# A change to a kernel

A Trainium2 kernel in raw Bass. Each change is traced through the code before it is run; then its result is given, and at the end why.

## The inputs

From the reference program:

~~~python
D_MODEL = 1024
BATCH = 1
SEQ = 2048
DEPTH = 1
MEM_LEN = 256
N_MIXERS = 2
CHUNK = 64
NORM_EPS = 1e-6
GLA_HEADS = 4
GLA_DK = (D_MODEL // 2) // GLA_HEADS
GLA_DV = D_MODEL // GLA_HEADS
GLA_GATE_RANK = 16
GLA_TAU = 16.0
HGRN_EXPAND = 128
HGRN_HEADS = D_MODEL // HGRN_EXPAND
HGRN_DF = HGRN_EXPAND
HGRN_FDIM = HGRN_HEADS * HGRN_DF
HGRN_DI = D_MODEL // HGRN_HEADS
XA_HEADS = 4
XA_DH = 128
XA_DIM = XA_HEADS * XA_DH
MLP_HIDDEN = 4 * D_MODEL
MIX_OUT_DIM = D_MODEL + XA_DIM
GLA_SPLITS = (GLA_HEADS * GLA_DK, GLA_HEADS * GLA_DK, GLA_HEADS * GLA_DV, GLA_GATE_RANK, D_MODEL, XA_DIM)
HGRN_SPLITS = (HGRN_FDIM, HGRN_FDIM, D_MODEL, D_MODEL, XA_DIM)
GLA_IN_DIM = sum(GLA_SPLITS)
HGRN_IN_DIM = sum(HGRN_SPLITS)
kernel_name = "hybrid_gla_hgrn2_memxattn_sqrelu"
_drawn_inputs = setup_inputs
def setup_inputs(seed: int = 0) -> dict:
    key = jax.random.key(seed)
    ks = jax.random.split(key, 20)
    n_gla = len(range(0, DEPTH, N_MIXERS))
    n_hgrn = len(range(1, DEPTH, N_MIXERS))
    f32 = jnp.float32
    def w(k, shape, fan_in):
        return jax.random.normal(k, shape, f32) * (fan_in ** -0.5)
    def gain(k, shape):
        return 1.0 + 0.02 * jax.random.normal(k, shape, f32)
    return {
        "x": jax.random.normal(ks[0], (BATCH, SEQ, D_MODEL), f32),
        "mem": jax.random.normal(ks[1], (BATCH, MEM_LEN, D_MODEL), f32),
        "norm_mix": gain(ks[2], (DEPTH, D_MODEL)),
        "norm_mem": gain(ks[3], (DEPTH, D_MODEL)),
        "w_kv": w(ks[4], (DEPTH, D_MODEL, 2 * XA_DIM), D_MODEL),
        "w_out": w(ks[5], (DEPTH, MIX_OUT_DIM, D_MODEL), MIX_OUT_DIM),
        "norm_mlp": gain(ks[6], (DEPTH, D_MODEL)),
        "w_up": w(ks[7], (DEPTH, D_MODEL, MLP_HIDDEN), D_MODEL),
        "w_down": w(ks[8], (DEPTH, MLP_HIDDEN, D_MODEL), MLP_HIDDEN),
        "gla_w_in": w(ks[9], (n_gla, D_MODEL, GLA_IN_DIM), D_MODEL),
        "gla_w_gate2": w(ks[10], (n_gla, GLA_GATE_RANK, GLA_HEADS * GLA_DK), GLA_GATE_RANK),
        "gla_b_gate": 0.1 * jax.random.normal(ks[11], (n_gla, GLA_HEADS * GLA_DK), f32),
        "gla_out_gain": gain(ks[12], (n_gla, GLA_DV)),
        "hgrn_w_in": w(ks[13], (n_hgrn, D_MODEL, HGRN_IN_DIM), D_MODEL),
        "hgrn_lower_bounds": 0.1 * jax.random.normal(ks[14], (DEPTH, HGRN_FDIM), f32),
        "hgrn_out_gain": gain(ks[15], (n_hgrn, HGRN_DI)),
        "final_norm": gain(ks[16], (D_MODEL,)),
    }
def setup_inputs(seed=0):
    import zlib
    import numpy as np
    out = dict(_drawn_inputs(seed))
    spreads = {}
    factors = {'norm_mix': 2.81,
     'norm_mem': 8.0,
     'norm_mlp': 9.997,
     'gla_out_gain': 18.874,
     'final_norm': 8.103}
    for name, (base, spread) in spreads.items():
        noise = np.random.default_rng([zlib.crc32(name.encode()), seed]).standard_normal(out[name].shape)
        drawn = base * np.exp(spread * noise) if base else spread * noise
        out[name] = __import__('jax').numpy.asarray(drawn.astype(out[name].dtype))
    for name, factor in factors.items():
        out[name] = (out[name] * factor).astype(out[name].dtype)
    return out
~~~

## The kernel

This version passes the check below. Parts that the changes do not touch are left out, as marked.

~~~python
from contextlib import ExitStack
import numpy as np
import concourse.bass as bass
from concourse import mybir
F32 = mybir.dt.float32
F32R = mybir.dt.float32r
BF16 = mybir.dt.bfloat16
U8 = mybir.dt.uint8
ALU = mybir.AluOpType
ACT = mybir.ActivationFunctionType
AX_X = mybir.AxisListType.X
P = 128
# ... lines 13 to 15 left out
BLOCK = 512
BLOCKS = SEQ // BLOCK
TILES = BLOCK // P
MEM = 256
MT = MEM // P
HEADS = 4
# ... lines 22 to 25 left out
TAU = 16.0
# ... lines 27 to 32 left out
COL_Q = 0
COL_K = COL_Q + HEADS * DK
COL_V = COL_K + HEADS * DK
# ... lines 36 to 47 stand in the diff
DECAYS = KEY_DECAY + 1
CHUNK = 2048
FCOLS = CHUNK // KD
KG = 4
# ... lines 52 to 87 left out
LATE_UP_A = (("M1", A11, 0), ("M2", A12, 1), ("M6", S2, 2), ("M5", S1, 3))
LATE_UP_B = (("M7", S3, 1), ("M3", S4, 0), ("M4", A22, 2))
# ... lines 90 to 114 left out
class Signal:
    def __init__(self, sem, before, per_block, step=1, first=None, second=None, skip=(0, 0), skip_from=0):
        self.sem, self.before, self.per_block, self.step = sem, before, per_block, step
        self.skip, self.skip_from = skip, skip_from
        self.first = per_block if first is None else first
        self.second = per_block if second is None else second
    def at(self, n, k):
        ahead = sum((self.first, self.second, self.per_block)[min(m, 2)] for m in range(n))
        if n and k >= self.skip_from:
            k -= self.skip[n > 1]
        return self.sem, (ahead + self.before + k + 1) * self.step
    def early(self, k):
        return self.sem, (k + 1) * self.step
# ... lines 128 to 131 left out
        self.count = [0] * 8
        self.place = {}
        for bank, name in uses:
            self.place[name] = (bank, self.count[bank])
            self.count[bank] += 1
def v_tiles(hs):
    first = 0 if hs % 2 else TILES // 2
# ... lines 139 to 149 left out
def block_uses(plain, last, v_sums):
# ... lines 151 to 171 left out
    for hs in range(STEPS):
# ... lines 173 to 179 left out
            for p in range(2):
                yield 6 + p, ("pT", TILES - 1, p)
# ... lines 182 to 188 stand in the diff
                yield use
    if plain:
# ... lines 191 to 197 left out
        elif what[0] in ("up a", "up b"):
# ... lines 199 to 282 left out
def build(nc, x, mem, norm_mix, norm_mem, w_kv, w_out, norm_mlp, w_up, w_down, w_in, w_gate2, b_gate,
          out_gain, final_norm, rung_masks, identity, scan_mask, x_columns, mem_columns, w_mix, w_out_mix, w_up_mix, w_in_hi, w_in_lo, w_v_hi, w_v_lo, out):
    with ExitStack() as ctx:
        def sb(name, shape, dt=F32):
            return ctx.enter_context(nc.sbuf_tensor(name, shape, dt))
        def sem(name):
            return ctx.enter_context(nc.semaphore(name))
        sb("first_line", [P, LINE // 4 - 32])
        h_hi = sb("h_hi", [P, KD, BLOCK], F32R)
        with ExitStack() as low:
            h_lo = low.enter_context(nc.sbuf_tensor("h_lo", [P, KD, BLOCK], F32R))
# ... lines 294 to 305 left out
        ident = sb("ident", [P, P])
        ones = sb("ones", [P, P])
        masks = sb("masks", [P, (RUNGS - 1) * COLS + ODD], U8)
# ... lines 309 to 327 left out
        with ExitStack() as mixers:
            def mx(name, shape, dt=F32):
                return mixers.enter_context(nc.sbuf_tensor(name, shape, dt))
            q = mx("q", [P, HEADS, BLOCK])
            k_ = mx("k", [P, HEADS, BLOCK])
            xq_a = mx("xq_a", [P, TILES, BLOCK])
# ... lines 334 to 341 stand in the diff
            inner_state = mx("inner_state", [P, HEADS, DV])
            mem_hi = mx("mem_hi", [P, XH, BLOCK], F32R)
            with ExitStack() as low:
                mem_lo = low.enter_context(nc.sbuf_tensor("mem_lo", [P, XH, BLOCK], F32R))
            memory = mx("memory", [P, KD, MEM])
            with ExitStack() as early:
                v_s43 = early.enter_context(nc.sbuf_tensor("v_s43", [P, 2, 2, KG, HALF], F32R))
            sr = mx("sr", [P, KD, BLOCK])
            v = mx("v", [P, TILES, D])
        with ExitStack() as mlp:
            u_hi = mlp.enter_context(nc.sbuf_tensor("u_hi", [P, RING, OPERANDS, HALF], F32R))
            u_lo = mlp.enter_context(nc.sbuf_tensor("u_lo", [P, RING, OPERANDS, HALF], F32R))
            mlp.enter_context(nc.sbuf_tensor("before_sr", [P, 256], F32))
            xres = mlp.enter_context(nc.sbuf_tensor("xres", [P, TILES, D], F32))
            xin = mlp.enter_context(nc.sbuf_tensor("xin", [P, TILES, D], F32))
            u_parts = mlp.enter_context(nc.sbuf_tensor("u_parts", [P, 8, HALF], F32))
        with ExitStack() as late:
            late.enter_context(nc.sbuf_tensor("before_s3_hi", [P, 7168], F32))
            s3_hi = late.enter_context(nc.sbuf_tensor("s3_hi", [P, KG, HALF], F32R))
            c_parts = late.enter_context(nc.sbuf_tensor("c_parts", [P, 3, HALF], F32))
            late.enter_context(nc.sbuf_tensor("before_s3_lo", [P, 7168], F32))
            s3_lo = late.enter_context(nc.sbuf_tensor("s3_lo", [P, KG, HALF], F32R))
            late_diag = late.enter_context(nc.sbuf_tensor("late_diag", [P, BLOCK], F32))
            late.enter_context(nc.sbuf_tensor("before_s1_hi", [P, 4608], F32))
            s1_hi = late.enter_context(nc.sbuf_tensor("s1_hi", [P, KG, HALF], F32R))
            s1_lo = late.enter_context(nc.sbuf_tensor("s1_lo", [P, KG, HALF], F32R))
# ... lines 368 to 373 stand in the diff
            s3_part = late.enter_context(nc.sbuf_tensor("s3_part", [P, KG, HALF], F32))
            late.enter_context(nc.sbuf_tensor("before_s3_sum", [P, 7168 + 768], F32))
            s3_sum = late.enter_context(nc.sbuf_tensor("s3_sum", [P, KG, HALF], F32))
            late.enter_context(nc.sbuf_tensor("before_s1_part", [P, 4608 + 512], F32))
            s1_part = late.enter_context(nc.sbuf_tensor("s1_part", [P, KG, HALF], F32))
            s1_sum = late.enter_context(nc.sbuf_tensor("s1_sum", [P, KG, HALF], F32))
            late.enter_context(nc.sbuf_tensor("over_s2_hi", [P, KG, HALF], F32))
            s2_sum = late.enter_context(nc.sbuf_tensor("s2_sum", [P, KG, HALF], F32))
        with ExitStack() as norm:
            hn = norm.enter_context(nc.sbuf_tensor("hn", [P, TILES, D], F32))
        with ExitStack() as mix:
            mix.enter_context(nc.sbuf_tensor("before_y_rows", [P, 47 * 256], F32))
            over_y_and_state = mix.enter_context(nc.sbuf_tensor("over_y_and_state", [P, 4, 512], F32))
        with ExitStack() as sums:
            sums.enter_context(nc.sbuf_tensor("over_q", [P, 8 * 256], F32))
            y_sum = sums.enter_context(nc.sbuf_tensor("y_sum", [P, 4, 2 * BLOCK], F32))
            sums.enter_context(nc.sbuf_tensor("over_b", [P, 11 * 256], F32))
            late_rows = sums.enter_context(nc.sbuf_tensor("late_rows", [P, TILES, BLOCK], F32))
            sums.enter_context(nc.sbuf_tensor("before_mem_sum", [P, 60 * 256], F32))
            mem_sum = sums.enter_context(nc.sbuf_tensor("mem_sum", [P, 4, BLOCK], F32))
            sums.enter_context(nc.sbuf_tensor("before_mem_a21", [P, BLOCK], F32))
            mem_a21 = sums.enter_context(nc.sbuf_tensor("mem_a21", [P, BLOCK], F32))
        with ExitStack() as split:
# ... lines 397 to 400 left out
            split.enter_context(nc.sbuf_tensor("before_inner_state", [P, 19 * 256], F32))
            y_hi_s = split.enter_context(nc.sbuf_tensor("y_hi_s", [P, 2 * BLOCK], F32R))
            split.enter_context(nc.sbuf_tensor("before_mem_sum_lo", [P, 48 * 256], F32))
            mem_sum_lo = split.enter_context(nc.sbuf_tensor("mem_sum_lo", [P, 4, BLOCK], F32R))
            mem_hi_e = split.enter_context(nc.sbuf_tensor("mem_hi_e", [P, 2, BLOCK], F32R))
# ... lines 406 to 414 left out
        early_h, late_h = (slice(0, HALF), slice(HALF, BLOCK))
# ... lines 416 to 419 left out
        up_mix_t2_t1 = tail[:].rearrange("p (e x) -> p e x", e=2)
        up_mix_t3_t4 = gain_fin[:].rearrange("p (e x) -> p e x", e=2)
        v_operand = {S1: v_s12[:, 0], S2: v_s12[:, 1], S3: v_s43[:, 1], S4: v_s43[:, 0]}
        v_total = {e: raw[:, s, CHUNK // 2:].rearrange("p (k t) -> p k t", k=KG) for s, e in enumerate((S1, S2))}
# ... lines 424 to 429 stand in the diff
        memory_rstd = xres[:, 0, MEM:2 * MEM]
        gain_mem = q[:, 0, 0:KD]
# ... lines 432 to 437 left out
        soft = sr[:, 0:HEADS, :]
# ... lines 439 to 441 left out
        banks = ctx.enter_context(nc.psum_tensor("banks", [P, 8, 512], F32))
        bank_full = [sem(f"bank_full{b}") for b in range(8)]
        bank_read = [sem(f"bank_read{b}") for b in range(8)]
# ... lines 445 to 487 left out
        ones_set = sem("ones_set")
# ... lines 489 to 494 left out
        soft_ready = Signal(sem("soft_ready"), 0, HEADS)
        soft_exp = Signal(sem("soft_exp"), 0, 1)
        b_ready = Signal(sem("b_ready"), 0, 1)
        top_ready = Signal(sem("top_ready"), 0, 2 * TILES)
# ... lines 499 to 507 stand in the diff
        chunk_decay_ready = Signal(sem("chunk_decay_ready"), 0, TILES)
        gate_tanh_ready = Signal(sem("gate_tanh_ready"), 0, KD)
# ... lines 510 to 519 left out
        mem_sum_step = Signal(sem("mem_sum_step"), 0, 4, 1, 0)
        mem_sum_hi_ready = Signal(sem("mem_sum_hi_ready"), 0, 4, 1, 0)
# ... lines 522 to 540 left out
        sums_order = (S1, S2, S4, S3)
        mix_loaded = [sem(f"mix_loaded{s}") for s in range(6)]
        mix_made = sem("mix_made")
# ... lines 544 to 549 stand in the diff
            ahead = sum(layout(m).uses.count[bank] for m in range(n))
            return bank, EARLY.count[bank] + ahead + index + more
        def full(n, name):
            bank, count = bank_count(n, name, 1)
            return bank_full[bank], count
        def empty(n, name):
            bank, count = bank_count(n, name, 0)
            return bank_read[bank], count
        def read(n, name):
            bank, count = bank_count(n, name, 1)
            return bank_read[bank], count
# ... lines 561 to 573 left out
        def bank_of(name):
            return (now[0] if name in now[0].place else EARLY).place[name][0]
        def bank(name):
            return banks[:, bank_of(name), :]
        def heads_of(ap, heads=HEADS):
            return ap.rearrange("p (h t) -> p h t", h=heads)
        def at_chunk(tensor, c):
            return tensor[:, :, c * P:(c + 1) * P]
        def odd(ap):
            return ap.rearrange("p h (s a) -> p h s a", a=2)[:, :, :, 1]
        def even(ap):
            return ap.rearrange("p h (s a) -> p h s a", a=2)[:, :, :, 0]
        def spans(ap, w, first, count):
            return ap.rearrange("p h (g x) -> p h g x", x=4 * w)[:, :, :, first * w:(first + count) * w]
# ... lines 588 to 590 left out
        def kind_cols(ap, w, kind):
            _, count, col = KINDS[kind]
            return ap[:, :, col:col + 32 * count].rearrange("p h (g x) -> p h g x", x=count * w)
# ... lines 594 to 626 left out
        def slot_uses(slot, n, steps=None):
            return sum(mix_slot(j) == slot for j in range(steps or MIX_STEPS + (OUT_MIX if n else 0)))
# ... lines 629 to 667 left out
        def _(sp):
# ... lines 669 to 727 left out
            def up_step_load():
                sp.wait_ge(mix_stored[4], 16 * slot_uses(4, 0, MIX_STEPS + 3))
                c = PLAIN_UPS
                for e in range(4):
                    source = wup[:, KG * (e // 2):KG * (e // 2 + 1), FCOLS * c + P * (e % 2):FCOLS * c + P * (e % 2 + 1)]
# ... lines 733 to 737 left out
            def load_late(n, s):
# ... lines 739 to 742 left out
                c, first = what[1], what[0] == "up a"
                sp.wait_ge(*hi_split.at(n, last_piece(i - 2)))
                sp.wait_ge(*lo_split.at(n, last_piece(i - 2)))
                cols, to = wup[:, :, FCOLS * c:FCOLS * (c + 1)], raw[:, i % 2, :]
# ... lines 747 to 765 left out
            def mix_load(j):
# ... lines 767 to 770 left out
                if j < MIX_STEPS:
                    source = wdown[:, 2 * j:2 * j + 2, :]
                else:
                    k = j - MIX_STEPS
                    first, step = (k, KG) if k < KG else (KD + k - KG, 2)
                    source = wout[:, first:first + step + 1:step, :]
# ... lines 777 to 932 left out
        def _(pool):
            nc.gpsimd.memset(ones[:], 1.0).then_inc(ones_set, 1)
# ... lines 935 to 941 left out
            for e in range(MT + TILES):
                which, t = (1, e) if e < TILES else (0, e - TILES)
                pool.wait_ge(*ms_ready.early(e))
# ... lines 945 to 947 left out
            for m in range(MT):
                pool.wait_ge(*rstd_ready.early(TILES + m))
                nc.gpsimd.tensor_tensor(memory_diag[:, m * P:(m + 1) * P], ident[:],
# ... lines 951 to 971 stand in the diff
                for e, tensor, decays in ends if state_goes_on(n, c) else ends[:1]:
                    pool.wait_ge(*decay_ready.at(n, c * DECAYS + e))
                    nc.gpsimd.tensor_tensor(at_chunk(tensor, c), at_chunk(tensor, c), decays, ALU.mult)\
                        .then_inc(product_ready.sem, 1)
            def pool_block(n, first):
                enter_block(n)
                for f in range(2):
                    pool.wait_ge(*read(n, ("k", 2 + f)))
# ... lines 980 to 983 left out
                def y_low(c, p):
                    pool.wait_ge(*y_hi_ready.at(n, p * TILES + c if first else Y_LOWS.index((c, p))))
                    hi = at_chunk(h_hi[:, 4 * p:4 * p + 4, :].bitcast(F32), c)
                    row = y_row(c) if first else row_of(c, p)
                    nc.gpsimd.tensor_tensor(at_chunk(h_lo[:, 4 * p:4 * p + 4, :], c), heads_of(row), hi,
# ... lines 989 to 995 stand in the diff
                        o_rsqrt(hs // 2 - 5)
                end_products(n, TILES - 1)
                if first:
# ... lines 999 to 1034 left out
        def _(act):
# ... lines 1036 to 1075 left out
            def first_split_hi(i):
# ... lines 1077 to 1084 left out
                source = third_kv if i == 2 else raw[:, i % 2, :]
# ... lines 1086 to 1091 left out
            for p in range(2):
                act.wait_ge(memory_loaded[p], 16)
                for k in range(p * KD // 2, (p + 1) * KD // 2):
                    nc.scalar.activation(memory_hi[:, k, :], memory[:, k, :], ACT.Copy,
                                         scale=gain_mem[:, k:k + 1]).then_inc(hi_part.sem, 1)
# ... lines 1097 to 1103 left out
            def first_x_high(k):
                act.wait_ge(*early_full(("x0T", k)))
                nc.scalar.activation(h_hi[:, k, :], bank(("x0T", k)), ACT.Copy,
                                     scale=gain_mix[:, k:k + 1]).then_inc(hi_part.sem, 1)
# ... lines 1108 to 1138 left out
            for n in range(BLOCKS):
# ... lines 1140 to 1155 left out
                def attention_exp(t):
                    for p in range(2):
# ... lines 1158 to 1163 left out
                        last.then_inc(bank_read[bank_of(("score", t, p))], 1)
# ... lines 1165 to 1167 left out
                def attention_hi(t):
                    for p in range(2):
                        act.wait_ge(*full(n, ("pv", t, p)))
                        if n:
                            to = (mem_sum[:, MEM_PLACE[S3], :], mem_sum[:, MEM_PLACE[S4], :], mem_a21[:],
                                  mem_sum[:, MEM_PLACE[S1], :])[2 * (t // 2) + p]
                            to = to.rearrange("p (k t) -> p k t", k=2)[:, :, (t % 2) * P:(t % 2 + 1) * P]
                            nc.scalar.activation(to, heads_of(bank(("pv", t, p))[:, 0:2 * P], 2), ACT.Copy)
# ... lines 1176 to 1184 stand in the diff
                    nc.scalar.activation(query_dec[:], query_dec[:], ACT.Exp, scale=1.0 / TAU)\
                        .then_inc(decay_ready.sem, 1)
                def end_decays(c):
                    act.wait_ge(*product_ready.at(n, c * DECAYS + QUERY_DECAY - 1))
                    nc.scalar.activation(query_dec[:, :, 0:P], at_chunk(b_, c), ACT.Exp, scale=1.0 / TAU)\
# ... lines 1190 to 1192 left out
                    act.wait_ge(*gap_ready.at(n, c * (DECAYS - 1) + QUERY_DECAY))
                    nc.scalar.activation(key_dec[:], key_dec[:], ACT.Exp, scale=1.0 / TAU).then_inc(decay_ready.sem, 1)
                    nc.scalar.activation(chunk_decay[:, c, :], b_[:, :, (c + 1) * P - 1], ACT.Exp, scale=1.0 / TAU)\
                        .then_inc(chunk_decay_ready.sem, 1)
                def t_high_part(k):
                    act.wait_ge(t_made, k + 1)
                    nc.scalar.activation(t_high, raw[:, 0, :], ACT.Copy).then_inc(t_high_made, 1)
                def v_high(e):
                    act.wait_ge(*v_sum_ready.at(n, V_SUMS.index(e)))
                    nc.scalar.activation(v_operand[e][:, 0], v_total[e], ACT.Copy).then_inc(v_high_ready.sem, 1)
# ... lines 1203 to 1260 left out
                def o_norm(c):
                    act.wait_ge(*o_rstd_ready.at(n, c))
                    for h in range(HEADS):
                        ins = nc.scalar.activation(
                            o_n[c][:, h * DV:(h + 1) * DV],
                            bank(("o", c, h // 2))[:, (h % 2) * DV:(h % 2 + 1) * DV], ACT.Copy,
                            scale=o_rstd[:, c, h:h + 1])
                        if h % 2:
                            ins.then_inc(bank_read[bank_of(("o", c, h // 2))], 1)
                def keys_back(c):
                    act.wait_ge(*full(n, ("kT", c)))
                    nc.scalar.activation(at_chunk(k_, c), heads_of(bank(("kT", c))), ACT.Copy)\
                        .then_inc(bank_read[bank_of(("kT", c))], 1)
                def y_high(c, p):
                    act.wait_ge(*read(n, ("oT", c, p)))
# ... lines 1276 to 1282 left out
                def y_sum_high(e):
                    act.wait_ge(*y_sum_ready.at(n, sums_order.index(e)))
                    if e == S3:
                        act.wait_ge(*read(n, ("su", TILES - 1, 1) if state_goes_on(n, TILES - 1) else ("o", TILES - 1, 1)))
                    nc.scalar.activation(y_sum_hi[e], y_sum[:, Y_PLACE[e], :], ACT.Copy)\
                        .then_inc(y_sum_hi_ready.sem, 1)
                def gate_tanh(f):
                    act.wait_ge(*empty(n, ("r", f)))
# ... lines 1291 to 1297 stand in the diff
                    if hs in (9, 11, 13):
                        keys_back(hs // 2 - 4)
# ... lines 1300 to 1313 left out
                    elif 0 <= before < 8 and before // 2 % 2 == 1:
# ... lines 1315 to 1320 left out
                        gate_tanh(hs - 9)
                    if hs % 4 == 3:
# ... lines 1323 to 1330 stand in the diff
                        t_high_part(2 + hs // 8)
                gate_tanh(KD - 1)
# ... lines 1333 to 1366 left out
                def h_high(h, g):
                    act.wait_ge(*full(n, ("hT", h, g)))
                    for j in range(2):
                        last = nc.scalar.activation(h_hi[:, 2 * g + j, h * 256:(h + 1) * 256],
                                                    bank(("hT", h, g))[:, j * 256:(j + 1) * 256], ACT.Copy,
                                                    scale=gain_mlp[:, 2 * g + j:2 * g + j + 1])
# ... lines 1373 to 1399 left out
                def relu_square(c, f):
                    part = b_parts if f else a_parts
# ... lines 1402 to 1618 left out
        def _(dve):
            steps = [0]
            def link(ins):
                steps[0] += 1
                ins.then_inc(dve_step, 1)
                dve.wait_ge(dve_step, steps[0])
# ... lines 1625 to 1681 left out
            def first_split_lo(i):
                source = third_kv if i == 2 else raw[:, i % 2, :]
# ... lines 1684 to 1742 left out
            for n in range(BLOCKS):
# ... lines 1744 to 1754 left out
                def attention_top(t):
                    for p in range(2):
# ... lines 1757 to 1759 left out
                        nc.vector.tensor_scalar(neg_top[:, t, 2 * p:2 * p + 2], top[:, t, 2 * p:2 * p + 2],
                                                -XSCALE, None, ALU.mult).then_inc(top_ready.sem, 1)
                def attention_norm(t):
                    for p in range(2):
                        dve.wait_ge(*read(n, ("score", t, p)))
                        link(nc.vector.reciprocal(rden[:, t, 2 * p:2 * p + 2], den[:, t, 2 * p:2 * p + 2]))
                        for h in (2 * p, 2 * p + 1):
                            row = probs[:, t % 2, h * MEM:(h + 1) * MEM]
                            last = nc.vector.tensor_scalar(row, row, rden[:, t, h:h + 1], None, ALU.mult)
                        last.then_inc(probs_ready.sem, 1)
                def attention_low(t):
                    for p in range(2):
                        dve.wait_ge(*hi_part.at(n, 2 * t + p))
                        nc.vector.tensor_tensor(
                            at_chunk(mem_lo[:, 2 * p:2 * p + 2, :], t), heads_of(bank(("pv", t, p))[:, 0:2 * P], 2),
                            at_chunk(mem_hi[:, 2 * p:2 * p + 2, :].bitcast(F32), t), ALU.subtract)\
                            .then_inc(bank_read[bank_of(("pv", t, p))], 1)
# ... lines 1777 to 1787 stand in the diff
                        dve.wait_ge(*product_ready.at(n, e - 1))
                    if rung > 1:
                        dve.wait_ge(*keys_ready.at(n, c * (RUNGS - 1) + rung - 2))
                    each = "p h (m w) -> p h m w"
                    nc.vector.tensor_tensor(
                        key_dec[:].rearrange(each, w=w),
                        b.rearrange(each, w=w)[:, :, :, w - 1:w].broadcast_to([P, HEADS, P // w, w]),
                        b.rearrange(each, w=w), ALU.subtract)
                    for kind, (first, count, _) in enumerate(KINDS):
                        last = nc.vector.tensor_tensor(kind_cols(query_dec, w, kind), spans(b, w, first, count),
                                                       span_end(b, w, first - 1, count), ALU.subtract)
                    last.then_inc(gap_ready.sem, 1)
                def rung_keys(c, rung):
                    dve.wait_ge(*decay_ready.at(n, c * DECAYS + rung - 1))
                    if rung > 1:
                        dve.wait_ge(*full(n, ("rung", c, rung - 1, 1)))
                    elif c:
# ... lines 1805 to 1811 stand in the diff
                    b = at_chunk(b_, c)
                    dve.wait_ge(*product_ready.at(n, c * DECAYS + QUERY_DECAY - 1))
                    dve.wait_ge(*keys_ready.at(n, c * (RUNGS - 1) + RUNGS - 2))
                    nc.vector.tensor_tensor(key_dec[:], b[:, :, P - 1:P].broadcast_to([P, HEADS, P]), b,
                                            ALU.subtract).then_inc(gap_ready.sem, 1)
                def silu(f):
                    name, row = ("r", f), scratch[:, f % 2, :]
                    if f == HEADS:
                        dve.wait_ge(mix_stored[1], 16 * slot_uses(1, n))
# ... lines 1821 to 1823 left out
                    link(nc.vector.tensor_scalar(row, row, 1.0, half_gain_o[:, f % 2:f % 2 + 1], ALU.add, ALU.mult))
                    nc.vector.tensor_tensor(sr[:, f, :], bank(name), row, ALU.mult)\
# ... lines 1826 to 1855 stand in the diff
                    dve.wait_ge(t_loaded, 16 * (k + 1))
                    link(nc.vector.tensor_tensor(b11, b12, b11, ALU.subtract))
                    nc.vector.tensor_tensor(b12, b22, b12, ALU.subtract)
                    link(nc.vector.tensor_tensor(b22, b22, b11, ALU.subtract))
# ... lines 1860 to 2007 left out
                for f in range(2):
                    dve.wait_ge(*read(n, ("q", 2 + f)))
# ... lines 2010 to 2017 stand in the diff
                        rung_keys(c, hs % 4)
                    if hs:
# ... lines 2020 to 2040 left out
                        continue
                    if hs % 4 == 3:
# ... lines 2043 to 2050 stand in the diff
                        o_mean_square(hs // 2 - 5)
                    if n:
                        for step in {8: (0, 1), 9: (2,), 11: (3,)}.get(hs, ()):
# ... lines 2054 to 2058 left out
                take_rung(TILES - 1, RUNGS - 1)
# ... lines 2060 to 2093 left out
                def h_low(h, g):
                    dve.wait_ge(*hi_part.at(n, 2 * TILES + h * (KD // 2) + g))
                    for j in range(2):
                        at, part = slice(h * 256, (h + 1) * 256), slice(j * 256, (j + 1) * 256)
# ... lines 2098 to 2186 left out
                def u_low(c, sums):
                    dve.wait_ge(*u_hi_ready.at(n, 2 * c + sums))
                    if sums:
                        dve.wait_ge(*sums_ready.at(n, c))
                        at, source = slice(3, 7), u_parts[:, 4:8, :]
                    else:
                        at, source = slice(0, 3), u_parts[:, 0:3, :]
# ... lines 2194 to 2430 left out
        def _(pe):
            pieces_done = [0]
            def after_chunk(ins):
                if pieces_done[0]:
                    ins.then_inc(weights_used.sem, pieces_done[0])
                pieces_done[0] = 0
# ... lines 2437 to 2520 left out
            def pe_block(n):
# ... lines 2522 to 2560 left out
                def probs_transposes(t):
                    for p in range(2):
                        name = ("pT", t, p)
                        pe.wait_ge(*empty(n, name))
# ... lines 2565 to 2568 left out
                        last.then_inc(bank_full[bank_of(name)], 1)
                def attention_values(t):
                    for p in range(2):
                        name = ("pv", t, p)
                        pe.wait_ge(*empty(n, name))
                        pe.wait_ge(*read(n, ("pT", t, p)))
                        for h in (2 * p, 2 * p + 1):
                            for m in range(MT):
                                last = pe.matmul(bank(name)[:, (h % 2) * P:(h % 2 + 1) * P], vm[:, m, h * P:(h + 1) * P],
                                                 probsT[:, t % 2, (h * MT + m) * P:(h * MT + m + 1) * P],
# ... lines 2579 to 2599 stand in the diff
                        ins.then_inc(bank_full[bank_of(name)], 1)
                def state_step(what, c):
                    if what == "kT":
                        name = ("kT", c)
                        pe.wait_ge(*empty(n, name))
                        pe.wait_ge(*product_ready.at(n, c * DECAYS + KEY_DECAY))
                        for h in range(HEADS):
                            last = pe.transpose(bank(name)[:, h * P:(h + 1) * P], k_[:, h, c * P:(c + 1) * P], ident[:])
                            if h == 0:
                                after_chunk(last)
                        last.then_inc(bank_full[bank_of(name)], 1)
                    elif what == "su":
                        pe.wait_ge(*read(n, ("kT", c)))
                        for p in range(2):
                            name = ("su", c, p)
                            pe.wait_ge(*empty(n, name))
                            pe.wait_ge(*read(n, ("v", V_ROWS[c // 2, p], c % 2) if v_by_sums(n) else ("v", p, c)))
# ... lines 2617 to 2684 left out
                def out_part(i, piece, pairs=(0, 1)):
                    name, part, k0 = out_pieces(n, i)[piece]
# ... lines 2687 to 2693 left out
                    for pair in pairs:
# ... lines 2695 to 2699 left out
                        left, to = out_operand(name, part, pair), bank(("out", name, pair))
# ... lines 2701 to 2724 left out
                def v_quarter(quarter):
# ... lines 2726 to 2739 left out
                    for k in (2 * piece, 2 * piece + 1):
                        if operand in V_SUMS:
                            left = (v_operand[operand][:, 0, k, at], v_operand[operand][:, 1, k, at])
                        else:
                            k0 = k if operand == A11 else KG + k
                            left = (h_hi[:, k0, at], h_lo[:, k0, at])
# ... lines 2746 to 2902 left out
                def down_chunk(s):
# ... lines 2904 to 2909 left out
                    ends = s == len(mlp_steps) - 1
# ... lines 2911 to 2916 left out
                def late_products(s, c, *names):
                    part = LATE_UP_A if mlp_steps[s][0] == "up a" else LATE_UP_B
# ... lines 2919 to 2985 left out
def shape_constants():
    s = np.arange(P)[:, None]
    masks = []
    for w in SPANS:
        for first, count, _ in KINDS:
# ... lines 2991 to 2997 stand in the diff
def columns(a):
    return a.T
# ... lines 3000 to 3007 left out
        args.append(nc.dram_tensor(name, a.shape, mybir.dt.from_np(a.dtype), kind="ExternalInput").ap())
# ... lines 3009 to 3029 left out
~~~

## The check

Each version is built for the chip and then run in the instruction-level simulator with its race detector on. The run must end, and the outputs must be finite and agree with the reference within bounds. A version can fail by a data race, a semaphore race, a deadlock, NaN or inf, wrong values, a read of memory that it has not written, or a refusal by the build. The simulator fills memory that was never written with NaN and refuses most reads of bytes that still belong to an earlier tile. The race detector takes semaphore waits and drains, with what follows from them, as order. Queue order serves between TensorE's matmuls and transposes, except in the row-tile case below; on another engine it does not order a compute instruction's write after an earlier compute instruction's read, whatever the distance. It also counts as data races, when nothing orders them, two engines on one PSUM bank and 32-partition quadrant, reads included; two matmuls from different row tiles of one tiling mode into one bank and quadrant; and two Pool instructions in which different Q7 cores both read or both write the same 16 partitions, the cores being counted from each operand's start partition. A wait on an engine's compute instruction covers its earlier compute instructions. Most reads of SBUF or PSUM bytes last written under another tensor's name are refused, padding included.

## Change 1, to the kernel above

~~~diff
--- before.py
+++ after.py
@@ -36,12 +36,13 @@
 COL_G = COL_V + HEADS * DV
 COL_R = COL_G + RANK
 COL_XQ = COL_R + D
-SPANS = [32, 8, 2]
+SPANS = [2, 32, 8]
 RUNGS = len(SPANS) + 1
-NEAR = 0
+DIAGONAL, PAIRS = 0, 1
 KINDS = [(1, 3, 0), (2, 2, 96), (3, 1, 160)]
 COLS = 192
 ODD = P // 2
+WIDE = COLS + ODD
 LINE = 512
 QUERY_DECAY = RUNGS - 1
 KEY_DECAY = QUERY_DECAY + 1
@@ -182,7 +183,7 @@
         if hs in (0, 2):
             for p in range(2):
                 yield p, ("pv", 2 + hs // 2, p)
-        for p in range(2):
+        for p in range(1 if hs % 4 == DIAGONAL else 2):
             yield 6 + p, ("rung", hs // 4, hs % 4, p)
         for what, c in STATE_STEPS.get(hs, ()):
             for use in state_uses(what, c, plain):
@@ -334,8 +335,7 @@
             b_ = mx("b", [P, HEADS, BLOCK])
             key_dec = mx("key_dec", [P, HEADS, P])
             query_dec = mx("query_dec", [P, HEADS, COLS])
-            queries = mx("queries", [P, HEADS, COLS])
-            near_dec = mx("near_dec", [P, HEADS, ODD])
+            queries = mx("queries", [P, HEADS, WIDE])
             keys = mx("keys", [P, HEADS, P])
             scratch = mx("scratch", [P, 2, BLOCK])
             y_rows = mx("y_rows", [P, 2, BLOCK])
@@ -368,6 +368,8 @@
             s2_hi = late.enter_context(nc.sbuf_tensor("s2_hi", [P, KG, HALF], F32R))
             s2_lo = late.enter_context(nc.sbuf_tensor("s2_lo", [P, KG, HALF], F32R))
             late.enter_context(nc.sbuf_tensor("over_u_parts", [P, 2048], F32))
+            with ExitStack() as diagonal:
+                diag = diagonal.enter_context(nc.sbuf_tensor("diag", [P, 2, HEADS, ODD], F32R))
             tail = late.enter_context(nc.sbuf_tensor("tail", [P, D], F32))
         with ExitStack() as late:
             late.enter_context(nc.sbuf_tensor("before_s3_part", [P, 7168], F32))
@@ -424,6 +426,7 @@
         v_total.update({e: sr[:, a:a + 2, :].rearrange("p a (b t) -> p (a b) t", b=2) for e, a in ((S4, 2), (S3, 6))})
         t_high = v_s12[:, 1].rearrange("p a k t -> p (a k t)")
         t_low = v_s12[:, 0].rearrange("p a k t -> p (a k t)")
+        diag_product = tail[:, 0:HEADS * ODD].rearrange("p (h x) -> p h x", h=HEADS)
         rstd_diag = xin[:, 0, 0:BLOCK]
         rstd_rows = xin[:, 1, 0:BLOCK]
         memory_diag = xres[:, 0, 0:MEM]
@@ -499,9 +502,9 @@
         probs_ready = Signal(sem("probs_ready"), 0, 2 * TILES)
         gap_ready = Signal(sem("gap_ready"), 0, TILES * (DECAYS - 1))
         plain_ready = Signal(sem("plain_ready"), 0, TILES)
-        near_gap = Signal(sem("near_gap"), 0, TILES)
-        near_decay = Signal(sem("near_decay"), 0, TILES)
-        near_product = Signal(sem("near_product"), 0, TILES)
+        diag_made = Signal(sem("diag_made"), 0, TILES)
+        diag_high_ready = Signal(sem("diag_high_ready"), 0, TILES)
+        diag_low_ready = Signal(sem("diag_low_ready"), 0, TILES)
         decay_ready = Signal(sem("decay_ready"), 0, TILES * DECAYS)
         product_ready = Signal(sem("product_ready"), 0, TILES * DECAYS)
         keys_ready = Signal(sem("keys_ready"), 0, TILES * (RUNGS - 1))
@@ -544,6 +547,7 @@
         mix_stored = [sem(f"mix_stored{s}") for s in range(6)]
         out_ready = Signal(sem("out_ready"), 0, TILES)
         dve_step = sem("dve_step")
+        ones_r = ones[:].bitcast(F32R)
         def bank_count(n, name, more):
             uses = layout(n).uses
             bank, index = uses.place[name]
@@ -951,21 +955,21 @@
                                         rstd[:, 0, m:m + 1].broadcast_to([P, P]), ALU.mult)\
                     .then_inc(memory_diag_ready, 1)
             def rung_products(n, c, rung):
-                if rung:
+                if rung > PAIRS:
                     pool.wait_ge(*full(n, ("rung", c, rung - 1, 1)))
                 elif c:
                     pool.wait_ge(*full(n, ("rung", c - 1, RUNGS - 1, 1)))
-                if rung == NEAR:
-                    pool.wait_ge(*near_decay.at(n, c))
-                    nc.gpsimd.tensor_tensor(queries[:, :, P:COLS], odd(at_chunk(q, c)), near_dec[:], ALU.mult)\
-                        .then_inc(near_product.sem, 1)
-                    return
                 pool.wait_ge(*decay_ready.at(n, c * DECAYS + rung - 1))
                 w = SPANS[rung - 1]
                 for kind, (first, count, _) in enumerate(KINDS):
                     last = nc.gpsimd.tensor_tensor(kind_cols(queries, w, kind), spans(at_chunk(q, c), w, first, count),
                                                    kind_cols(query_dec, w, kind), ALU.mult)
                 last.then_inc(product_ready.sem, 1)
+            def diagonal_products(n, c):
+                if c:
+                    pool.wait_ge(*full(n, ("rung", c - 1, DIAGONAL, 0)))
+                nc.gpsimd.tensor_tensor(diag_product, even(at_chunk(q, c)), even(at_chunk(k_, c)), ALU.mult)\
+                    .then_inc(diag_made.sem, 1)
             def end_products(n, c):
                 pool.wait_ge(*full(n, ("rung", c, RUNGS - 1, 1)))
                 ends = ((QUERY_DECAY, q, query_dec[:, :, 0:P]), (KEY_DECAY, k_, key_dec[:]))
@@ -989,7 +993,12 @@
                                             ALU.subtract).then_inc(mix_ready.sem, 1)
                 for hs in range(STEPS):
                     c = hs // 4
-                    rung_products(n, c, hs % 4)
+                    if hs == 0:
+                        diagonal_products(n, 0)
+                    if hs % 4 != DIAGONAL:
+                        rung_products(n, c, hs % 4)
+                    if hs % 4 == PAIRS and c + 1 < TILES:
+                        diagonal_products(n, c + 1)
                     if hs % 4 == 0 and c:
                         end_products(n, c - 1)
                     if hs in (10, 12, 14):
@@ -1176,9 +1185,9 @@
                         nc.scalar.activation(at_chunk(mem_hi[:, 2 * p:2 * p + 2, :], t),
                                              heads_of(bank(("pv", t, p))[:, 0:2 * P], 2), ACT.Copy)\
                             .then_inc(hi_part.sem, 1)
-                def near_decays(c):
-                    act.wait_ge(*near_gap.at(n, c))
-                    nc.scalar.activation(near_dec[:], near_dec[:], ACT.Exp, scale=1.0 / TAU).then_inc(near_decay.sem, 1)
+                def diagonal_high(c):
+                    act.wait_ge(*diag_made.at(n, c))
+                    nc.scalar.activation(diag[:, 1], diag_product, ACT.Copy).then_inc(diag_high_ready.sem, 1)
                 def rung_decays(c, rung):
                     act.wait_ge(*gap_ready.at(n, c * (DECAYS - 1) + rung - 1))
                     nc.scalar.activation(key_dec[:], key_dec[:], ACT.Exp, scale=1.0 / TAU)
@@ -1291,7 +1300,7 @@
                     act.wait_ge(*full(n, ("r", f)))
                     nc.scalar.activation(scratch[:, f % 2, :], bank(("r", f)), ACT.Tanh, scale=0.5)\
                         .then_inc(gate_tanh_ready.sem, 1)
-                near_decays(0)
+                diagonal_high(0)
                 rung_decays(0, 1)
                 for hs in range(STEPS):
                     i, c = C_V + hs // 2 + (c_r - C_R if hs >= 8 else 0), hs // 4
@@ -1323,8 +1332,8 @@
                         end_decays(c)
                     elif hs:
                         rung_decays(c, hs % 4 + 1)
-                    if hs % 4 == 1 and c + 1 < TILES:
-                        near_decays(c + 1)
+                    if hs % 4 == 2 and c + 1 < TILES:
+                        diagonal_high(c + 1)
                     if n and hs in (12, 14):
                         mem_sum_high((S1, S2)[hs // 2 - 6])
                     if n == 1 and hs in (2, 8):
@@ -1777,11 +1786,10 @@
                 def copy_k(f):
                     dve.wait_ge(*full(n, ("k", f)))
                     nc.vector.tensor_copy(k_[:, f, :], bank(("k", f))).then_inc(bank_read[bank_of(("k", f))], 1)
-                def near_gaps(c):
-                    if c:
-                        dve.wait_ge(*near_product.at(n, c - 1))
-                    b = at_chunk(b_, c)
-                    nc.vector.tensor_tensor(near_dec[:], odd(b), even(b), ALU.subtract).then_inc(near_gap.sem, 1)
+                def diagonal_low(c):
+                    dve.wait_ge(*diag_high_ready.at(n, c))
+                    nc.vector.tensor_tensor(diag[:, 0], diag_product, diag[:, 1].bitcast(F32), ALU.subtract)\
+                        .then_inc(diag_low_ready.sem, 1)
                 def rung_gaps(c, rung):
                     e, w, b = c * DECAYS + rung - 1, SPANS[rung - 1], at_chunk(b_, c)
                     if e:
@@ -1805,7 +1813,7 @@
                         dve.wait_ge(*full(n, ("rung", c - 1, RUNGS - 1, 1)))
                     nc.vector.tensor_tensor(keys[:], at_chunk(k_, c), key_dec[:], ALU.mult).then_inc(keys_ready.sem, 1)
                 def plain_queries(c):
-                    nc.vector.tensor_copy(queries[:, :, 0:P], at_chunk(q, c)).then_inc(plain_ready.sem, 1)
+                    nc.vector.tensor_copy(queries[:, :, COLS:], odd(at_chunk(q, c))).then_inc(plain_ready.sem, 1)
                 def end_gap(c):
                     if not state_goes_on(n, c):
                         return
@@ -1826,30 +1834,33 @@
                         .then_inc(bank_read[bank_of(name)], 1)
                 def take_rung(c, rung):
                     attention = heads_of(xq_a[:, c, :])
-                    pairs = [(attention[:, 2 * p:2 * p + 2],
-                              heads_of(bank(("rung", c, rung, p))[:, 0:2 * COLS], 2)) for p in range(2)]
+                    if rung == DIAGONAL:
+                        dve.wait_ge(*full(n, ("rung", c, rung, 0)))
+                        link(nc.vector.nop())
+                        nc.vector.tensor_tensor(even(attention), heads_of(bank(("rung", c, rung, 0))[:, 0:HEADS * ODD]),
+                                                even(ident[:].unsqueeze(1).broadcast_to([P, HEADS, P])), ALU.mult)\
+                            .then_inc(bank_read[bank_of(("rung", c, rung, 0))], 1)
+                        return
                     for p in range(2):
                         dve.wait_ge(*full(n, ("rung", c, rung, p)))
-                        if p == 0:
-                            link(nc.vector.nop())
-                    if rung == NEAR:
-                        mask = masks[:, (RUNGS - 1) * COLS:].unsqueeze(1).broadcast_to([P, 2, ODD])
-                        for p, (to, source) in enumerate(pairs):
-                            link(nc.vector.tensor_tensor(to, source[:, :, 0:P],
-                                                         ident[:].unsqueeze(1).broadcast_to([P, 2, P]), ALU.mult))
-                            nc.vector.copy_predicated(odd(to), mask, source[:, :, P:COLS])\
-                                .then_inc(bank_read[bank_of(("rung", c, rung, p))], 1)
-                        return
+                    link(nc.vector.nop())
+                    source = banks[:, 6:8, :].rearrange("p b (h x) -> p (b h) x", h=2)
+                    if rung == PAIRS:
+                        mask = masks[:, (RUNGS - 1) * COLS:].unsqueeze(1).broadcast_to([P, HEADS, ODD])
+                        link(nc.vector.tensor_tensor(odd(attention), source[:, :, COLS:], mask, ALU.mult))
                     w, base = SPANS[rung - 1], (rung - 1) * COLS
                     for kind, (first, count, col) in enumerate(KINDS):
                         at = slice(base + col, base + col + 32 * count)
-                        mask = masks[:, at].unsqueeze(1).broadcast_to([P, 2, 32 * count])\
-                            .rearrange("p h (g x) -> p h g x", x=count * w)
-                        for p, (to, source) in enumerate(pairs):
-                            ins = nc.vector.copy_predicated(spans(to, w, first, count), mask, kind_cols(source, w, kind))
-                            if kind == len(KINDS) - 1:
-                                ins.then_inc(bank_read[bank_of(("rung", c, rung, p))], 1)
-                            elif p == 1:
+                        ends = kind == len(KINDS) - 1
+                        for heads in (slice(0, 2), slice(2, 4)) if ends else (slice(0, HEADS),):
+                            part = heads.stop - heads.start
+                            mask = masks[:, at].unsqueeze(1).broadcast_to([P, part, 32 * count])\
+                                .rearrange("p h (g x) -> p h g x", x=count * w)
+                            ins = nc.vector.copy_predicated(spans(attention[:, heads], w, first, count), mask,
+                                                            kind_cols(source[:, heads], w, kind))
+                            if ends:
+                                ins.then_inc(bank_read[6 + heads.start // 2], 1)
+                            else:
                                 link(ins)
                 def t_sums(k):
                     b11, b12, b21, b22 = (raw[:, 0, 512 * e:512 * (e + 1)] for e in range(4))
@@ -2010,8 +2021,8 @@
                 if n:
                     dve.wait_ge(mix_stored[5], 16 * slot_uses(5, n))
                 plain_queries(0)
-                near_gaps(0)
                 rung_gaps(0, 1)
+                diagonal_low(0)
                 for hs in range(STEPS):
                     i, c = C_V + hs // 2 + (c_r - C_R if hs >= 8 else 0), hs // 4
                     if hs % 4:
@@ -2043,8 +2054,8 @@
                         end_gap(c)
                     elif hs:
                         rung_gaps(c, hs % 4 + 1)
-                    if hs % 4 == 1 and c + 1 < TILES:
-                        near_gaps(c + 1)
+                    if hs % 4 == 3 and c + 1 < TILES:
+                        diagonal_low(c + 1)
                     if hs in (10, 12, 14):
                         silu(hs - 9)
                         update_state(hs // 2 - 5)
@@ -2579,21 +2590,28 @@
                                                  start=m == 0, stop=m == MT - 1)
                         last.then_inc(bank_full[bank_of(name)], 1)
                 def rung_scores(c, rung):
-                    if rung == NEAR:
-                        if c == 0:
-                            for f in range(2):
-                                pe.wait_ge(*read(n, ("k", 2 + f)))
+                    if rung == DIAGONAL:
+                        name = ("rung", c, rung, 0)
+                        pe.wait_ge(*diag_low_ready.at(n, c))
+                        pe.wait_ge(*empty(n, name))
+                        for part in (1, 0):
+                            ins = pe.matmul(bank(name)[:, 0:HEADS * ODD], ones_r, diag[:, part],
+                                            start=part == 1, stop=part == 0)
+                            if part:
+                                after_chunk(ins)
+                        ins.then_inc(bank_full[bank_of(name)], 1)
+                        return
+                    if rung == PAIRS:
                         pe.wait_ge(*plain_ready.at(n, c))
-                        pe.wait_ge(*near_product.at(n, c))
-                    else:
-                        pe.wait_ge(*product_ready.at(n, c * DECAYS + rung - 1))
-                        pe.wait_ge(*keys_ready.at(n, c * (RUNGS - 1) + rung - 1))
+                    pe.wait_ge(*product_ready.at(n, c * DECAYS + rung - 1))
+                    pe.wait_ge(*keys_ready.at(n, c * (RUNGS - 1) + rung - 1))
+                    cols = WIDE if rung == PAIRS else COLS
                     for p in range(2):
                         name = ("rung", c, rung, p)
                         pe.wait_ge(*empty(n, name))
                         for h in (2 * p, 2 * p + 1):
-                            left = k_[:, h, c * P:(c + 1) * P] if rung == NEAR else keys[:, h, :]
-                            ins = pe.matmul(bank(name)[:, (h % 2) * COLS:(h % 2 + 1) * COLS], left, queries[:, h, :],
+                            at = (h % 2) * WIDE
+                            ins = pe.matmul(bank(name)[:, at:at + cols], keys[:, h, :], queries[:, h, 0:cols],
                                             start=True, stop=True)
                             if h == 0:
                                 after_chunk(ins)
@@ -2991,7 +3009,7 @@
             t = np.arange(P).reshape(-1, 4 * w)[:, first * w:(first + count) * w].reshape(1, -1)
             masks.append((s // (4 * w) == t // (4 * w)) & (s // w % 4 == first - 1))
     t = np.arange(1, P, 2)[None, :]
-    masks = np.concatenate(masks + [s == t - 1], axis=1).astype(np.uint8)
+    masks = np.concatenate(masks + [(s == t - 1) | (s == t)], axis=1).astype(np.uint8)
     scan = np.ones((P, BLOCK), np.uint8)
     scan[:, ::P] = 0
     return {"rung_masks": masks, "identity": np.eye(P, dtype=np.float32), "scan_mask": scan}
~~~

### Trace

1. Hunks in order.
   - Constants: SPANS goes from [32, 8, 2] to [2, 32, 8]. DIAGONAL=0, PAIRS=1 and WIDE=192+64=256 are new.
   - `block_uses`: rung 0 takes bank 6 only.
   - SBUF: `queries` becomes [P,4,256] and `near_dec` goes. `diag` [P,2,4,64] F32R is laid under `tail`. `diag_product` is `tail[:, 0:256]`.
   - Semaphores: the three near signals become `diag_made`, `diag_high_ready` and `diag_low_ready`, each 4 per block. `ones_r` is new.
   - Pool: `diagonal_products` is new and `rung_products` handles rungs 1 to 3.
   - ACT: `diagonal_high`. DVE: `diagonal_low`, `plain_queries` into columns 192 to 255, and a new `take_rung`. PE: a new `rung_scores`. Masks: the last group gains s == t.

2. Sizes. Before, `queries` held 768 words and `near_dec` 256. Now `queries` holds 1024 words, so `keys` and all that follow stay in place. `diag` is 512 words inside `tail`'s 1024, closed before `tail` opens. There is no growth.

3. Do the count constants still hold? RUNGS=4, QUERY_DECAY=3, KEY_DECAY=4, DECAYS=5, as before. Rungs 1 to 3 use indices 0 to 2. The removed rung 0 path signalled only `near_product`, never `product_ready`, so that count is unchanged.

4. Arithmetic, even t. Pool forms q·k per feature. ACT writes the rounded part to `diag[:, 1]`, and DVE writes the remainder to `diag[:, 0]`. PE sums over partitions with ones, part 1 with start and part 0 with stop, into the same 256 columns. Every output row s holds the diagonal value, and `even(ident)` keeps s == t and writes zeros elsewhere in even columns. This is the wanted diagonal.

5. Arithmetic, odd t. For w=2, `key_dec` is exp((b[s+1]-b[s])/TAU) at even s and 1 at odd s. The plain odd queries times `keys` then give the decayed score for s=t-1 and the plain score for s=t, exactly what the mask `(s == t - 1) | (s == t)` keeps. Rejected products are finite, being bounded by decays of such short spans. Masks are built by looping over SPANS and `base = (rung - 1) * COLS` follows the same order, so the reordering agrees.

6. Is every attention column written before `copy_predicated`? DIAGONAL writes all even columns and PAIRS all odd ones. PAIRS first waits for both fulls, which order DIAGONAL's earlier DVE write through PE's wait on `bank_read`, and the multiply is itself linked. The w=2 predicated copies follow, then 32 and 8. The spans cover disjoint pairs, so the order among rungs does not matter.

7. Overlap of `diag` and `diag_product`. `diag[:, 0]` is words 0 to 255, the same bytes as `diag_product`; `diag[:, 1]` is words 256 to 511. ACT reads the product after `diag_made` and writes the other half. DVE waits `diag_high_ready`, reads both and writes `diag[:, 0]` elementwise in place. PE reads both halves as `diag`. Names: tail is read as tail and diag as diag. The next product waits `full(n, ("rung", c - 1, DIAGONAL, 0))`, which follows the PE read, and that follows DVE through `diag_low_ready`. No reader is overtaken.

8. PSUM layout and release. PE writes h%2 at 256 words, 256 columns for PAIRS and 192 otherwise. `banks[:, 6:8, :]` splits into h=2, x=256; the strides 512 and 256 merge to four heads. DVE waits both fulls. Kinds 0 and 1 cross both banks and are linked. Kind 2 runs heads 0:2 (bank 6) and signals bank 6, then heads 2:4 (bank 7) and signals bank 7. PE can re-enter bank 6 while DVE reads only bank 7. The PSUM rules of the Trainium skill place the conflict per bank and quadrant, so these do not collide. The PAIRS multiply reading columns 192 on is linked too. Rung 0 has one use of bank 6, one full and one read; bank 7 has none, matching `block_uses`.

9. Is operand legality kept? The multiply has PSUM F32 and SBUF U8 inputs, one PSUM input, which the skill's PSUM page allows. The matmul is F32R by F32R with N=256. `ones_r` holds exact ones. Pool touches SBUF only.

10. Queries reuse. `plain_queries(c)` writes columns 192 on, last read by PAIRS of c-1, while Pool writes 0 to 191. Pool's PAIRS with c>0 waits the full of (c-1, 3, 1). PE waits `plain_ready` in PAIRS. The later call of `plain_queries` is left out; the old form overwrote columns also used by rung 3, so its place must already follow rung 3 of c-1.

11. `keys` reuse. The removed PE wait on ("k", 2+f) guarded a direct read of `k_`. PE now reads `keys` after `keys_ready`, and DVE made them.

12. Deadlock, start of block: Pool product 0, ACT high(0), ACT decays(0,1) after DVE's gap, DVE low(0). DVE issues `rung_gaps(0, 1)` before it waits, so no cycle forms. Middle: at hs=5 Pool does rung 1 of c=1, then product 2, needing the full of (1,0). ACT takes high(2) at hs=6, DVE low(2) at hs=7, PE uses it at hs=8. Last: product 3 at hs=9, high at 10, low at 11, PE at 12. No call occurs for c=4. Each signal is raised four times.

13. Does Pool's first product see q and k? Formerly it waited `near_decay`, which covered ACT and DVE work. Now only the waits at `pool_block`'s head stand before it: `read(n, ("k", 2 + f))` is printed, and lines 980 to 983 are left out. DVE's `copy_k` is covered by that read. Coverage of the q copies is not printed; it may come from a left-out wait or through bank reuse. The printed lines prove no gap.

14. `tail` also serves as `up_mix_t2_t1` and for its own late use. Those users, and the orders around them at a block's start, are left out. Nothing printed shows an unordered store or read, though the first Pool write at c=0 has no wait of its own.

15. Weighing: values, banks, counts and the in-place overlay close. The riskiest new access is Pool's c=0 read of `q` and write of `tail`; the only printed line ahead of it is the `read(n, ("k", 2 + f))` wait. If it failed it would be a data race. The forecast is a pass, with that reserve.

Verdict before the run: it passes the check (chance of passing: 66 in 100).

### Result

The version failed with a data race.

~~~text
RaceCondition: Single-core race (core 0)
READ(diag) without proper synchronization with prior op WRITE(mem_hi_e) which is Activation instruction #554, but this READ is only synchronized with Activation instructions through #543.
Prior Instruction I-3193 : ACT Activation wait:S[mem_sum_step]>=3 out=[dt.float32r@mem_hi_e_set:[[1024, 128], [1, 512]]] in=[dt.float32@mem_sum_set:[[2048, 128], [1, 512]], 0, 1, 0] func=ActivationFunctionType.Copy  update:S[mem_sum_hi_ready]++1
Current Instruction I-16665 :  PE Matmult wait:S[bank_read6]>=45 out=[dt.float32@banks_set+3072:[[4096, 128], [1, 256]]] in=[dt.float32r@diag_set+256:[[512, 128], [1, 256]], dt.float32r@ones_set:[[128, 128], [1, 128]]] start_tensor_calc=True stop_tensor_calc=False tile_size=(128, 128) tile_position=(0, 0) 
~~~

## Trying a fix

The message sets PE's read of `diag[:, 1]` (`diag_set+256`) against Activation #554, which writes 512 words of `mem_hi_e`; PE is ordered only through #543. From the overlays' common base, `before_mem_sum_lo` ends at word 26368, so `mem_hi_e` starts at 28416. `over_u_parts` ends there too: `diag` covers `mem_hi_e[:, 0]` exactly. `mem_sum_step` has `first` 0, so count 3 is index 2 of block 1. The write is likely `mem_sum_high(S1)` at hs 12. Its own wait is met by DVE steps through hs 9, whereas tile 3's diagonal matmuls are at hs 12. Placing `diag` under `tail` set this off. ACT must wait for tile 3's DIAGONAL full; this keeps the layout and covers Pool, DVE and PE.

~~~diff
--- before.py
+++ after.py
@@ -1336,4 +1336,5 @@
                         diagonal_high(c + 1)
                     if n and hs in (12, 14):
+                        act.wait_ge(*full(n, ("rung", TILES - 1, DIAGONAL, 0)))
                         mem_sum_high((S1, S2)[hs // 2 - 6])
                     if n == 1 and hs in (2, 8):
~~~

The full follows both diagonal matmuls, and PE's `diag_low_ready` wait puts the earlier `diag` accesses before it, so the overwrite comes last. No later tile uses `diag` in that block. The wait at hs 14 is redundant. The risk is a cycle if PE, before rung (3, 0), needs ACT work placed after this call; its printed producers come earlier. Left-out PE order and later uses of `tail` remain. No count or space changes, so a pass is likely. Chance of passing: 77 in 100.

The patched version passed the check.

The pass confirms that ordering ACT's call at hs 12 after tile 3's full cures the race; the patched version was not run on a chip. All of the change stays. Given up is ACT running past tile 3's diagonal matmuls at hs 12. The second wait, at hs 14, asks for the same count and adds nothing. That the write is `mem_sum_high(S1)` rests on its left-out body, and the try says likely. The try's word 26368 also rests on left-out lines, 397 to 400. The printed tensors of the `split` stack up to `before_mem_sum_lo` come to 18176 words, and the other 8192 are inferred: `before_inner_state` then ends at word 13056, where `inner_state` begins.

## Why change 1 failed

The deciding rule is the check's: only semaphore waits and drains, with what follows from them, order two engines. `diag_low_ready` orders PE behind the high part, but nothing orders ACT's later write behind PE. Before the change `near_dec` had words 10240 to 10495 of the mixers, which `mem_hi_e`, starting at 28416, does not reach. The Trainium skill's architecture page calls unsynchronised access to one memory a real hazard. On a chip PE could multiply memory sums in place of the high part (not run).

The trace in hindsight. Step 7 went wrong. It compared `diag` only with `diag_product` and concluded "No reader is overtaken". Step 14 then named `up_mix_t2_t1` and the late use as the other users of `tail`, and never compared the address with the `sums` and `split` stacks, so its "Nothing printed shows an unordered store or read" was unfounded. Step 15 repeated the error when it counted the in-place overlay among the things that close.

The printed sizes, with the names of the spacers, would have led there, and the printed `if n and hs in (12, 14)` would have given the time: `diagonal_high(3)` runs at hs 10 and PE uses the result at hs 12. No printed wait on ACT between hs 10 and that call covers PE's read.

The reserve in steps 14 and 15 was about Pool's first accesses at c = 0, which are others than the reported one. The patched version leaves them as they were and passes, though the printed lines do not show which waits order the read of `q` and the write of `tail`. Steps 3, 5 and 8, on the counts, the masks and the banks, hold on recounting.

To carry over. When a change lays a new buffer in a hand-made overlay, add up the words of every stack that shares the base, and check each tensor on those bytes for writers that run while the new buffer is live, and for values still to be read when the new buffer is first written. Signals around the new buffer do not by themselves hold back another tensor's writer.
